# A change to a kernel

A Trainium2 kernel in raw Bass. Each change is traced through the code before it is run; then its result is given, and at the end why.

## The inputs

From the reference program:

~~~python
D_MODEL = 2048
BATCH = 1
SEQ = 512
DEPTH = 1
D_INNER = D_MODEL
GLA_WIDTH = D_INNER // 2
GLA_HEADS = 4
GLA_HEAD_V = GLA_WIDTH // GLA_HEADS
GLA_HEAD_K = GLA_HEAD_V // 2
GLA_KEY_WIDTH = GLA_HEADS * GLA_HEAD_K
GLA_LOWRANK = 16
GLA_TAU = 16.0
HGRN_WIDTH = D_INNER - GLA_WIDTH
HGRN_EXPAND = 128
HGRN_HEADS = HGRN_WIDTH // HGRN_EXPAND
HGRN_HEAD_V = HGRN_WIDTH // HGRN_HEADS
CHUNK = 64
EPS = 1e-6
SPLIT_SIZES = (GLA_KEY_WIDTH, GLA_KEY_WIDTH, GLA_WIDTH, GLA_WIDTH, GLA_LOWRANK,
               HGRN_WIDTH, HGRN_WIDTH, HGRN_WIDTH, HGRN_WIDTH)
D_PROJ = sum(SPLIT_SIZES)
kernel_name = "hymba_gla_hgrn2_parallel_layer"
_drawn_inputs = setup_inputs
def setup_inputs(seed: int = 0) -> dict:
    key = jax.random.key(seed)
    ks = jax.random.split(key, 12)
    f32 = jnp.float32
    x = jax.random.normal(ks[0], (BATCH, SEQ, D_MODEL), f32)
    norm_w = 1.0 + 0.02 * jax.random.normal(ks[1], (DEPTH, D_MODEL), f32)
    w_in = jax.random.normal(ks[2], (DEPTH, D_MODEL, D_PROJ), f32) * D_MODEL ** -0.5
    gla_w_up = jax.random.normal(ks[3], (DEPTH, GLA_LOWRANK, GLA_KEY_WIDTH), f32) * GLA_LOWRANK ** -0.5
    gla_b_up = 0.1 * jax.random.normal(ks[4], (DEPTH, GLA_KEY_WIDTH), f32)
    gla_norm_w = 1.0 + 0.02 * jax.random.normal(ks[5], (DEPTH, GLA_WIDTH), f32)
    hgrn_lb_logits = 0.5 * jax.random.normal(ks[6], (DEPTH + 1, HGRN_WIDTH), f32)
    hgrn_norm_w = 1.0 + 0.02 * jax.random.normal(ks[7], (DEPTH, HGRN_WIDTH), f32)
    w_out = jax.random.normal(ks[8], (DEPTH, D_INNER, D_MODEL), f32) * D_INNER ** -0.5
    final_norm_w = 1.0 + 0.02 * jax.random.normal(ks[9], (D_MODEL,), f32)
    return {"x": x, "norm_w": norm_w, "w_in": w_in, "gla_w_up": gla_w_up,
            "gla_b_up": gla_b_up, "gla_norm_w": gla_norm_w,
            "hgrn_lb_logits": hgrn_lb_logits, "hgrn_norm_w": hgrn_norm_w,
            "w_out": w_out, "final_norm_w": final_norm_w}
def setup_inputs(seed=0):
    import zlib
    import numpy as np
    out = dict(_drawn_inputs(seed))
    spreads = {}
    factors = {'gla_b_up': 3.589, 'gla_norm_w': 7.445, 'hgrn_norm_w': 7.912, 'final_norm_w': 2.786}
    for name, (base, spread) in spreads.items():
        noise = np.random.default_rng([zlib.crc32(name.encode()), seed]).standard_normal(out[name].shape)
        drawn = base * np.exp(spread * noise) if base else spread * noise
        out[name] = __import__('jax').numpy.asarray(drawn.astype(out[name].dtype))
    for name, factor in factors.items():
        out[name] = (out[name] * factor).astype(out[name].dtype)
    return out
~~~

## The kernel

This version passes the check below. Parts that the changes do not touch are left out, as marked.

~~~python
from contextlib import ExitStack
import concourse.bass as bass
from concourse import mybir
ALU = mybir.AluOpType
ACT = mybir.ActivationFunctionType
F32 = mybir.dt.float32
F32R = mybir.dt.float32r
U8 = mybir.dt.uint8
P = 128
T = 512
D = 2048
NT = T // P
KT = D // P
GLA_H, HG_H = 4, 8
LOWRANK = 16
# ... lines 16 to 18 left out
GW = 512
PK = 2
NP = KT // PK
RAW, SPL = 2, 4
LEAD = 3
C_GQ, C_GK, C_GV, C_GG = 0, 512, 1024, 2048
C_LR = 3072
C_HQ, C_HF, C_HI, C_HG = 3088, 4112, 5136, 6160
G_V, G_A, G_C, G_E, G_F, G_END = 0, 2, 4, 8, 12, 16
HP = NP // 2
LNEXP = "natural_log_exp_and_others"
QUAD = 4
LV = {3: 16, 4: 32, 5: 64}
NL, PACKED = 5, 4
NEXP, NARG = 9, 7
N_EXP, N_ARG = {3: 7, 4: 8, 5: 9}, {3: 5, 4: 6, 5: 7}
R_LOG, R_BUP, R_GNW, R_HNW, R_END = 0, 16, 20, 28, 36
# ... lines 36 to 42 stand in the diff
D_PRODUCTS = [("W", "A12", "B21"), ("X", "A11", "B11"), ("Y", "S1", "X1"), ("X", "S2", "X2"), ("Z", "A22", "X4"),
              ("X", "S3", "X3"), ("W", "S4", "B22")]
D_ADDS = (3, 5)
D_N, ND = G_C * NP, 4 * len(D_PRODUCTS)
def first_piece(G):
    return G * NP if isinstance(G, int) and G < G_C else G * NP + ND
F_N = first_piece(G_F)
HT = T // 2
OPERANDS = [("S1", 0), ("A11", 0), ("S3", 0), ("S2", 0), ("A11", 1), ("S3", 1), ("A12", 0), ("A22", 0), ("S4", 0),
            ("A12", 1), ("S1", 1), ("S2", 1), ("A22", 1), ("S4", 1)]
SUMS = [("S3", 0), ("S1", 0), ("S2", 0), ("S3", 1), ("S4", 0), ("S1", 1), ("S2", 1), ("S4", 1)]
PRODUCTS = [("Z", "A11"), ("W", "A12"), ("X", "A11"), ("Y", "S1"), ("X", "S2"), ("W", "A22"), ("Y", "S4"), ("X", "S3"),
            ("Z", "S2"), ("Y", "S1"), ("Z", "S3"), ("W", "A22"), ("Y", "S4"), ("X", "A12")]
ADDS_ON = (4, 6, 7, 8, 10, 12)
TAKEN_FIRST = {4: 2, 5: 1, 6: 3, 7: 4, 8: 0, 9: 6, 10: 8, 11: 5, 12: 9, 13: 7}
BLOCKS = {"B11": (0, 0), "B12": (0, 1), "B21": (1, 0), "B22": (1, 1)}
COPIED = [("X1", "B11"), ("X3", "B12"), ("X2", "B22"), ("X4", "B21")]
ADDED = [("X1", "B12"), ("X3", "B22"), ("X2", "X1"), ("X4", "X2")]
XS = [name for name, _ in COPIED]
# ... lines 62 to 67 left out
NPROD = len(PRODUCTS)
# ... lines 69 to 82 left out
def hymba_kernel(nc, x, norm_w, w_in, gla_w_up, gla_b_up, gla_norm_w, lb_logits, hgrn_norm_w, w_out,
                 final_norm_w, out):
    with ExitStack() as ctx:
        place = {}
        def sb(name, shape, dt=F32):
            place[name] = -(-nc.sbuf_base // 32) * 32
# ... lines 89 to 93 left out
        h_hi = sb("h_hi", [P, KT, T], F32R)
        h_lo = sb("h_lo", [P, KT, T], F32R)
# ... lines 96 to 98 left out
        feat = sb("feat", [P, 24, T])
        val = sb("val", [P, NT, 1024])
        bcum = sb("bcum", [P, T])
        gdec = sb("gdec", [P, T])
        ex_all = sb("ex", [P, 4 * T])
        ex = [ex_all[:, i * T:(i + 1) * T] for i in range(4)]
        eq4 = ex_all[:, 2 * T:2 * T + NT * QW]
        kl = [sb(f"kl{i}", [P, T]) for i in range(2)]
        ql = [sb("ql0", [P, T]), sb("ql1", [P, T // 2])]
# ... lines 108 to 110 left out
        att = sb("att", [P, T])
        state = sb("state", [P, 3 * P])
        vst = [sb(f"vst{i}", [P, NT, P]) for i in range(2)]
        sq_lo = sb("sq_lo", [P, T], F32R)
# ... lines 115 to 117 left out
        reset = sb("reset", [P, T], U8)
        mask0 = sb("mask0", [P, P], U8)
        mask_q = sb("mask_q", [P, 3, 2 * P // (4 * QUAD)], U8)
        mask16 = sb("mask16", [P, T // 2], U8)
# ... lines 122 to 128 left out
        cst = sb("cst", [P, 4])
        rsum = sb("rsum", [P, NT])
        rs = sb("rs", [P, 4 * NT])
        sums_at = place["feat"] + 16 * T * 4
        s_hi = nc.alloc_sbuf_tensor_at("s_hi", [P, 3, KT // 2, HT], F32R, offset=sums_at)
        s_lo = nc.alloc_sbuf_tensor_at("s_lo", [P, 3, KT // 2, HT], F32R, offset=sums_at + 3 * KT * HT * 2)
        t_sum = nc.alloc_sbuf_tensor_at("t_sum", [P, KT // 2, HT], F32, offset=sums_at + 5 * KT * HT * 2)
        y_low = nc.alloc_sbuf_tensor_at("y_low", [P, 2, D], F32, offset=sums_at + 6 * KT * HT * 2)
        y_w = nc.alloc_sbuf_tensor_at("y_w", [P, 2, GW], F32, offset=sums_at)
        fjunk = nc.alloc_sbuf_tensor_at("fjunk", [P, D // 2], F32, offset=place["sq_lo"])
        w_sum = nc.dram_tensor("w_sum", (3, len(XS), QP, P, PK, GW), F32, kind="Internal").ap()
        vd = nc.dram_tensor("vd", (16, P, NT, P), F32, kind="Internal").ap()
        d_at = {"S1": place["bcum"] + KT * HT * 4, "S2": place["bcum"], "S3": place["val"]}
        d_hi = {n: nc.alloc_sbuf_tensor_at(f"d_hi_{n}", [P, KT // 2, HT], F32R, offset=at) for n, at in d_at.items()}
        d_lo = {n: nc.alloc_sbuf_tensor_at(f"d_lo_{n}", [P, KT // 2, HT], F32R, offset=at + KT * HT * 2)
                for n, at in d_at.items()}
        d_hi["S4"], d_lo["S4"] = d_hi["S1"], d_lo["S1"]
# ... lines 146 to 151 stand in the diff
        st = ps("st")
        side = [sc[0], sc[1], po, st]
        xin = feat[:, 0:16, :].rearrange("p (t a) n -> p t (a n)", t=NT)
        nwb = feat[:, 16:20, :].rearrange("p a n -> p (a n)")
        nrow = val[0:1, 0:2, :].rearrange("p a n -> p (a n)")
        ones = kd[:, 0:P]
        sq_hi = lrw.rearrange("p k r -> p (k r)")
        junk = feat[:, 20:24, :].rearrange("p a n -> p (a n)")
        lr_raw = bcum[:, 0:KT * LOWRANK].rearrange("p (k r) -> p k r", k=KT)
        wup = ex[1]
        lr3 = sq_lo
        wup3 = sq_hi
        prow = ex[3]
        y = [y_low[:, 0, :], y_low[:, 1, :], feat[:, 0:4, :].rearrange("p a n -> p (a n)"),
             feat[:, 4:8, :].rearrange("p a n -> p (a n)")]
        fnb = feat[:, 12:16, :].rearrange("p a n -> p (a n)")
        banks = {"X": main[0:2], "Y": main[2:4], "Z": sc, "W": [po, st]}
        d_banks = {"X": main[0:2], "Y": main[2:4], "Z": sc, "W": [po, st]}
        d_t, d_u, *d_v = [feat[:, 16 + i, :].rearrange("p (a n) -> p a n", a=PK) for i in range(4)]
        def d_operand(name, n):
# ... lines 172 to 176 left out
            if name[1] == "2":
                ts = slice(HT, T)
# ... lines 179 to 183 left out
        def operand(name, b):
            t = slice(4 * b, 4 * b + 4)
            g, h = slice(8 + 4 * b, 12 + 4 * b), slice(0, HT)
            late = slice(HT, T)
            at = {"A11": (feat[:, t, h], h_hi[:, t, h], h_lo[:, t, h]),
# ... lines 189 to 194 left out
            return at[name]
# ... lines 196 to 226 left out
        mid_ok, ln_ok, s_step, norm_ok = sem("mid_ok"), sem("ln_ok"), sem("s_step"), sem("norm_ok")
# ... lines 228 to 255 left out
        def weight_piece(pair, name, q):
            if name in XS:
                return w_sum[pair, XS.index(name), q]
            kh, nh = BLOCKS[name]
            r0, c0 = (kh * KT // 2 + q * PK) * P, pair * D // 2 + nh * GW
            if pair == 2:
                c0 = C_HI + nh * GW
                return w_in[r0:r0 + PK * P, c0:c0 + GW].rearrange("(k p) n -> p k n", p=P)
            return w_out[r0:r0 + PK * P, c0:c0 + GW].rearrange("(k p) n -> p k n", p=P)
        def wait_bank(eng, G, c):
            if c < 3:
                eng.wait_ge(full, G * 3 + (c + 1))
            else:
                eng.wait_ge(piece_done, first_piece(G) + NP)
        def queries(l):
            return ql[0 if l in (0, PACKED) else 1]
        def values_in(at):
            return v_in if at["nx"] == 2 else vh_in
# ... lines 274 to 285 stand in the diff
            def group(src, col, G, pieces=range(NP)):
                for p in pieces:
                    n = first_piece(G) + p
                    s = p % RAW
                    last = QP if isinstance(G, int) and G == G_C and p < RAW else RAW
                    if not (isinstance(n, int) and n < RAW):
                        sp.wait_ge(lo_ok, n - last + 1)
                    rows = src[p * PK * P:(p + 1) * PK * P, bass.ds(col, GW)]
                    sp.dma_start(raw[:, s, :, :], rows.rearrange("(k p) n -> p k n", p=P)).then_inc(raw_in[s], 16)
            sp.dma_start(nrow, norm_w.rearrange("(o n) -> o n", o=1)).then_inc(nw_in, 16)
            def x_tile(t):
                sp.dma_start(xin[:, t, :], x[t * P:(t + 1) * P, :]).then_inc(x_in[t], 16)
            x_tile(0)
            group(w_in, C_GV, G_V, range(0, 2))
            x_tile(1)
            group(w_in, C_GV, G_V, range(2, 4))
            x_tile(2)
# ... lines 303 to 307 left out
            for d in range(ND):
# ... lines 309 to 316 left out
                elif q < RAW:
# ... lines 318 to 328 left out
            sp.wait_ge(norm_ok, 16)
            for t in range(2):
                sp.dma_start(y[t], x[t * P:(t + 1) * P, :]).then_inc(x2_in[t], 16)
            for f in range(NF):
# ... lines 333 to 339 left out
                elif idx == 1:
# ... lines 341 to 360 left out
        def _(pool):
# ... lines 362 to 381 left out
            s, m = LV[3], gdec[:, 0:T // 2]
# ... lines 383 to 421 left out
        def _(pe):
            def products(p, c, tokens_stationary):
                s = p % SPL
                cs = slice(c * P, (c + 1) * P)
                for kk in range(PK):
# ... lines 427 to 433 left out
                    for j, (a, b) in enumerate(pairs):
                        mm = pe.matmul(main[c][:, :], a, b, start=(k == 0 and j == 0), stop=(k == KT - 1 and j == 2))
                if c == 3:
                    mm.then_inc(piece_done, 1)
                elif p == NP - 1:
                    mm.then_inc(full, 1)
            def group(G, tokens_stationary, tasks=None, pieces=range(NP), before=lambda p: None):
                tasks = tasks or {}
                for p in pieces:
                    before(p)
                    pe.wait_ge(lo_ok, first_piece(G) + (p + 1))
                    for c in range(4):
                        if p == 0:
                            pe.wait_ge(free[c], G * 1)
                        products(p, c, tokens_stationary)
                        for f in tasks.get(4 * p + c, ()):
                            f()
            def by_tile(G, pieces, before=lambda p, c: None, after=lambda p, c: None):
                for c in range(4):
                    for p in pieces:
                        if c == 0:
                            pe.wait_ge(lo_ok, G * NP + (p + 1))
                        before(p, c)
                        products(p, c, True)
# ... lines 458 to 463 stand in the diff
                        mm = pe.transpose(st[:, c * P:(c + 1) * P], kd[:, c * P:(c + 1) * P], ident[:, :])
                    mm.then_inc(kT_ps, 1)
# ... lines 466 to 473 stand in the diff
                                    to, at, w = c % 2 * QW + b * QW // NB, c * QW + b * QW // NB, QW // NB
                                elif l == PACKED and b >= NB // 2:
                                    to = at = c * P + P // 2
                                    w = P // 2
# ... lines 478 to 484 stand in the diff
                        mm.then_inc(sc_ps, 1)
                    return f
                def update(xx):
                    def f():
                        if xx == 0:
                            pe.wait_ge(kT_ok, H + 1)
                        pe.wait_ge(values_in(at)[xx if nx == 2 else at["slot"]], at["loads"])
                        for c in range(3):
                            mm = pe.matmul(st[:, c * P:(c + 1) * P], kdT[:, c * P:(c + 1) * P], vs(xx)[:, c, :],
                                           start=True, stop=True)
                        mm.then_inc(u_ps, 1)
                    return f
                def outputs(xx):
                    def f():
                        pe.wait_ge(sc_ok, H * NL + NL)
                        pe.wait_ge(s_ok, X + (xx + 1))
                        if xx:
                            pe.wait_ge(po_read, at["n"] + 1)
                        elif not (isinstance(X, int) and X == 0):
                            pe.wait_ge(norm_ok, X * 1)
                        for c in range(NT):
                            cs = slice(c * P, (c + 1) * P)
                            mm = pe.matmul(po[:, cs], vs(xx)[:, c, :], att[:, cs], start=True, stop=(c == 0))
                            if c:
                                before = slice((c - 1) * P, c * P)
                                mm = pe.matmul(po[:, cs], state[:, before], qe[at["slot"]][:, before],
                                               start=False, stop=True)
                        mm.then_inc(o_ps, 1)
                    return f
                def meansq():
                    pe.wait_ge(sq_cut, H + 1)
                    pe.matmul(po[:, :], ones_r[:, :], sq_hi, start=True, stop=False)
                    pe.matmul(po[:, :], ones_r[:, :], sq_lo[:, :], start=False, stop=True).then_inc(ms_ps, 1)
                def vs(xx):
                    return vst[xx] if nx == 2 else vst_h[at["slot"]]
                todo = {}
                todo.setdefault(at["T"], []).append(transposes)
                for l in range(NL):
                    todo.setdefault(at["L"][l], []).append(level(l))
                for xx in range(nx):
                    todo.setdefault(at["U"][xx], []).append(update(xx))
                    todo.setdefault(at["O"][xx], []).append(outputs(xx))
                todo.setdefault(at["M"], []).append(meansq)
# ... lines 528 to 534 left out
            def transposes(t, half):
                pe.wait_ge(xn_ok, 2 * t + half + 1)
                for j in (2 * half, 2 * half + 1):
                    if t:
                        pe.wait_ge(xt_lo, 4 * (t - 1) + j + 1)
                    for k in range(4 * j, 4 * j + 4):
                        mm = pe.transpose(side[j][:, (k % 4) * P:(k % 4 + 1) * P], xin[:, t, k * P:(k + 1) * P],
                                          ident[:, :])
                    mm.then_inc(xt_ps, 1)
# ... lines 544 to 548 left out
            def after(p, c):
# ... lines 550 to 556 left out
                elif p == 1 and c < 3:
                    for half in range(2):
                        transposes(c + 1, half)
            def filler(n):
                for _ in range(n):
                    pe.transpose(main[1][:, 0:P], ident[:, :], ident[:, :])
            def low_rank():
                pe.wait_ge(lrw_ok, 1)
                for k in range(KT):
                    pe.matmul(st[0:2 * LOWRANK, :], lrw[:, k, :], h_hi[:, k, :], start=(k == 0), stop=False)
                    mm = pe.matmul(st[0:2 * LOWRANK, :], lrw[:, k, :], h_lo[:, k, :], start=False, stop=(k == KT - 1))
                mm.then_inc(lr_ps, 1)
            def parameters():
                pe.wait_ge(par_in, 64)
                pe.transpose(po[:, 0:R_END], prow[0:R_END, 0:P], ident[0:R_END, 0:R_END]).then_inc(par_ps, 1)
# ... lines 572 to 586 left out
            def d_piece(idx, q):
                bank, name, _ = D_PRODUCTS[idx]
                hi, lo = d_operand(name, q)
                for kk in range(PK):
                    for a in range(2):
                        ts = slice(a * P, (a + 1) * P)
                        for j, (left, right) in enumerate(((hi[:, kk, ts], w_hi[:, q, kk, :]),
                                                           (hi[:, kk, ts], w_lo[:, q, kk, :]),
                                                           (lo[:, kk, ts], w_hi[:, q, kk, :]))):
                            mm = pe.matmul(d_banks[bank][a][:, :], left, right,
                                           start=(q == 0 and kk == 0 and j == 0 and idx not in D_ADDS),
                                           stop=(q == QP - 1 and kk == PK - 1 and j == 2), skip_group_check=True)
                mm.then_inc(piece_done, 1)
            pe.wait_ge(z_abs, 4)
            pe.wait_ge(z_ok, 4)
            for idx, (_, name, _) in enumerate(D_PRODUCTS):
                if idx in (1, 2):
                    for c in (2 * idx - 2, 2 * idx - 1):
                        pe.wait_ge(free[c], G_C)
                if idx in D_ADDS:
                    pe.wait_ge(d_out, 1 + D_ADDS.index(idx))
                for q in range(QP):
                    if name[0] == "S":
                        pe.wait_ge(d_low, d_sum(name) + q + 1)
                    pe.wait_ge(lo_ok, D_N + idx * QP + q + 1)
                    d_piece(idx, q)
# ... lines 613 to 620 stand in the diff
            group(G_C + 1, False, head_tasks(gla_at(1) | earlier))
            for h in range(2):
                group(G_C + 2 + h, False, both(head_tasks(gla_at(2 + h) | shared), head_tasks(hg_at(0, h) | second)))
            def hg_pair(m):
# ... lines 625 to 631 stand in the diff
                group(i + G_E, False, hg_pair(i * 2 + 2))
            group(G_E + 2, False, hg_pair(6))
            group(G_E + 3, False)
            def out_piece(idx, q, halves=(0, 1), cols=slice(0, GW), other=None):
                bank, name = PRODUCTS[idx]
                for kk in range(PK):
                    k = q * PK + kk
                    for a in halves:
                        hi, lo = stationary(name, k, a)
                        for j, (left, right) in enumerate(((hi, w_hi[:, q, kk, cols]), (hi, w_lo[:, q, kk, cols]),
                                                           (lo, w_hi[:, q, kk, cols]))):
                            mm = pe.matmul(banks[other or bank][a][:, cols], left, right,
                                           start=(k == 0 and j == 0 and idx not in ADDS_ON),
                                           stop=(k == KT // 2 - 1 and j == 2), skip_group_check=True)
                return mm
            pe.wait_ge(norm_ok, 16)
            for idx in range(NPROD):
# ... lines 649 to 654 left out
                for q in range(QP):
# ... lines 656 to 660 left out
                    else:
                        mm = out_piece(idx, q, (0,))
            mm.then_inc(half_done, 1)
            for bank, cols in (("X", slice(0, GW // 2)), ("W", slice(GW // 2, GW))):
                pe.wait_ge(taken, 12)
                for q in range(QP):
                    mm = out_piece(NPROD - 1, q, (1,), cols, bank)
                mm.then_inc(half_done, 1)
        @block.scalar
        def _(act):
            step = Steps(act, a_step)
            def split(G, p):
                q = p + LEAD
                if isinstance(G, int) and G * NP + q >= G_END * NP:
                    return
                extra = (first_piece(G) - G * NP if isinstance(G, int) else ND) and QP // RAW * 16
                act.wait_ge(raw_in[q % RAW], G * (NP // RAW * 16) + extra + 16 * (q // RAW + 1))
                if not (isinstance(G, int) and G * NP + q < SPL):
# ... lines 679 to 691 left out
            def head(at, q_tile):
                H, X, nx, slot, n = at["H"], at["X"], at["nx"], at["slot"], at["n"]
# ... lines 694 to 702 left out
                def values():
                    for xx in range(nx):
                        to = vst[xx] if nx == 2 else vst_h[slot]
                        act.dma_start(to[:, :, :], vd[bass.ds(at["R"] + xx, 1), :, :, :].rearrange(
                            "o p c n -> p (o c) n")).then_inc(values_in(at)[xx if nx == 2 else slot], 16)
                def early():
                    e(2, ex[2][:, 0:3 * P], ex[2][:, 0:3 * P])
                    e(2, ex[3][:, 0:3 * P], bcum[:, P:T])
# ... lines 711 to 716 left out
                def quads():
                    e(4, kl[1][:, :], kl[1][:, :])
                    e(4, eq4, eq4)
                def keys():
                    act.wait_ge(kT_ps, H + 1)
                    act.activation(kdT[:, :], st[:, 0:3 * P], ACT.Copy).then_inc(kT_ok, 1)
                def take(xx):
                    def f():
                        act.wait_ge(o_ps, X + (xx + 1))
                        act.activation(feat[:, q_tile + xx, :], po[:, :], ACT.Copy)
                        if nx == 2 and xx == 0:
                            act.activation(sq_first[:, :], po[:, :], ACT.Square).then_inc(po_read, 1)
                            return
                        if nx == 1:
                            act.activation(sq_hi, po[:, :], ACT.Square).then_inc(o_ok, 1)
                            act.wait_ge(o_ok, H + 1)
                        act.activation(po[:, :], po[:, :], ACT.Square).then_inc(sq_ok, 1)
                        if nx == 2:
                            act.wait_ge(sq_sum, n + 1)
                            act.activation(sq_hi, po[:, :], ACT.Copy).then_inc(o_ok, 1)
                    return f
                def rstd():
                    act.wait_ge(ms_ps, H + 1)
                    act.activation(po[:, :], po[:, :], ACT.Ln, bias=cst[:, 0:1],
                                   scale=2.0 ** -LN_SHIFT / (P * nx)).then_inc(ln_ok, 1)
                    act.wait_ge(ln_ok, H + 1)
                    act.activation(po[:, :], po[:, :], ACT.Exp, bias=cst[:, 1:2], scale=-0.5).then_inc(rstd_ok, 1)
                return dict(decay=decay, early=early, values=values, level=level, quads=quads, keys=keys, take=take, rstd=rstd)
# ... lines 745 to 813 left out
            def values_out(half, c):
                def f():
                    act.wait_ge(free[c], G_V + half + 1)
                    act.dma_start(vd[4 * half:4 * half + 4, :, c, :].rearrange("x p n -> p x n"),
                                  val[:, c, half * GW:(half + 1) * GW].rearrange("p (x n) -> p x n", x=4)).then_inc(
# ... lines 819 to 834 left out
            def hi_tiles(need, slot, half, tile):
                def f():
                    act.wait_ge(d_out, need)
                    for a in range(2):
                        act.dma_start(vd[8 + 4 * half:12 + 4 * half, :, tile + a, :].rearrange("x p n -> p x n"),
                                      feat[:, slot + a, :].rearrange("p (x n) -> p x n", x=4)).then_inc(hi_out, 16)
                return f
            def copies(pieces, slot, bank):
                def f():
                    act.wait_ge(piece_done, D_N + pieces)
                    for a in range(2):
                        mm = act.activation(feat[:, slot + a, :], d_banks[bank][a][:, :], ACT.Copy)
                    mm.then_inc(d_copied, 1)
# ... lines 848 to 853 left out
            for d in range(LEAD, ND + LEAD):
# ... lines 855 to 867 left out
                if d - LEAD == 25:
                    gla_head(0)["early"]()
            def hg_head(m, u):
                return head(hg_at(m, u), m + (8 + u))
            def gla_steps(h, nxt=()):
                g = gla_head(h)
                lv = g["level"]
                todo = {0: [g["values"], g["early"]], 1: [g["quads"], g["keys"], lv(3)], 2: [lv(4), lv(5)],
                        4: [g["take"](0)], 5: [g["take"](1)], 7: [g["rstd"]]}
                if nxt:
                    todo[6] = [f for x in nxt for f in (x["values"], x["early"])]
                return todo
            def shared_steps(h):
# ... lines 881 to 883 left out
                nxt = [nxt["decay"]] * h + [nxt["values"], nxt["early"]]
                return {0: [g["quads"], g["keys"], a(3)], 1: [a(4), a(5)],
                        2: [s["decay"], s["values"], s["early"], g["take"](0)],
                        3: [g["take"](1)], 4: [s["quads"], s["keys"], b(3)], 5: [g["rstd"], b(4), b(5)],
# ... lines 888 to 899 left out
            def hg_pair(m, more=True):
                hs = [hg_head(m, u) for u in range(3 if more else 2)]
                todo = {}
                for u in range(2):
                    h, nxt, lv, z = hs[u], hs[u + 1:u + 2], hs[u]["level"], 4 * u
                    todo[z] = [h["quads"], h["keys"], lv(3)]
                    todo[z + 1] = [lv(4), lv(5)]
                    todo[z + 2] = [f for x in nxt for f in (x["decay"], x["values"], x["early"])] + [h["take"](0)]
# ... lines 908 to 916 left out
            def high(name, b):
                def f():
# ... lines 919 to 923 left out
                    value, hi, _ = operand(name, b)
# ... lines 925 to 997 left out
        def _(dve):
            step = Steps(dve, v_step)
            def split(G, p):
                q = p + LEAD
                if isinstance(G, int) and G * NP + q >= G_END * NP:
                    return
                dve.wait_ge(hi_ok, first_piece(G) + (q + 1))
                dve.tensor_tensor(w_lo[:, q % SPL, :, :], raw[:, q % RAW, :, :], w_hi[:, q % SPL, :, :],
                                  ALU.subtract).then_inc(lo_ok, 1)
            def group(G, tasks, take, first=0):
                for p in range(NP):
                    if p >= first:
                        split(G, p)
                    for f in tasks.get(p, ()):
                        f()
                for c in range(4):
                    wait_bank(dve, G, c)
                    take(c)
                for f in tasks.get("end", ()):
# ... lines 1017 to 1022 stand in the diff
                    return v[:, :, 0, :], v[:, :, 1, :]
                def groups(ap):
                    return ap.rearrange("p (b g r) -> p b g r", g=2, r=4 * QUAD)
                def later(ap, at, w):
                    v = ap.rearrange("p (b n) -> p b n", n=QW // NB)[:, :, at:at + 2 * w]
                    return v.rearrange("p b (g r) -> p b g r", r=w)
                def quad_args():
                    dve.wait_ge(qe_ok, H + 1)
                    b4 = bcum[:, :].rearrange("p (b r) -> p b r", r=QUAD)
                    dve.tensor_tensor(kl[1][:, :].rearrange("p (b r) -> p b r", r=QUAD),
                                      b4[:, :, QUAD - 1:QUAD].to_broadcast([P, T // QUAD, QUAD]), b4, ALU.subtract)
                    b = groups(bcum[:, :])
                    for v, (at, w) in enumerate(LATER):
                        ref = b[:, :, :, QUAD * v + QUAD - 1:QUAD * v + QUAD]
                        mm = dve.tensor_tensor(later(eq4, at, w), b[:, :, :, 4 * QUAD - w:],
                                               ref.to_broadcast([P, NT * NB, 2, w]), ALU.subtract)
                    mm.then_inc(arg_ok, 1)
                def quad_scale():
                    dve.wait_ge(exp_ok, H * NEXP + 6)
                    dve.tensor_tensor(kl[1][:, :], k, kl[1][:, :], ALU.mult)
                    for v, (at, w) in enumerate(LATER):
                        mm = dve.tensor_tensor(later(eq4, at, w), groups(q)[:, :, :, 4 * QUAD - w:],
                                               later(eq4, at, w), ALU.mult)
                    mm.then_inc(lvl_ok, 2)
                def arg(l):
                    s = LV[l]
                    bk, bq = halves(bcum[:, :], s)
                    ek, eq = halves(ex[EXL[l]][:, :], s)
                    ref = bk[:, :, s - 1:s].to_broadcast([P, T // (2 * s), s])
                    dve.wait_ge(lvl_ok, H * NL + (4 if l == 5 else 1))
                    dve.tensor_tensor(ek, ref, bk, ALU.subtract)
                    dve.tensor_tensor(eq, bq, ref, ALU.subtract).then_inc(arg_ok, 1)
                def scale(l):
                    s = LV[l]
                    dve.wait_ge(exp_ok, H * NEXP + N_EXP[l])
# ... lines 1058 to 1064 stand in the diff
                                          ALU.mult).then_inc(lvl_ok, 1)
                        return
                    def half(ap):
                        v = ap.rearrange("p (c h n) -> p c h n", h=2, n=P // 2)[:, :, l - PACKED, :]
                        return v.rearrange("p c (b s) -> p c b s", s=s)
                    def chunks(ap):
                        return ap.rearrange("p (c b) s -> p c b s", c=NT)
                    dve.tensor_tensor(half(kl[1][:, :]), chunks(kh), chunks(ek), ALU.mult)
                    mm = dve.tensor_tensor(half(queries(PACKED)[:, :]), chunks(qh), chunks(eq), ALU.mult)
                    if l > PACKED:
                        mm.then_inc(lvl_ok, 1)
                def scores(l):
                    if l:
                        dve.wait_ge(sc_ok, H * NL + l)
                    dve.wait_ge(sc_ps, H * NL + (l + 1))
                    dve.sem_inc(sc_seen, 1)
                    if l == 0:
                        dve.copy_predicated(
                            att[:, :].rearrange("p (c n) -> p c n", c=NT),
                            mask0[:, :].rearrange("p (o n) -> p o n", o=1).to_broadcast([P, NT, P]),
                            sc[0][:, :].rearrange("p (c n) -> p c n", c=NT)).then_inc(sc_ok, 1)
                    elif l in (1, 2):
# ... lines 1087 to 1093 stand in the diff
                                dve.sem_inc(sc_seen, 1)
                            dve.copy_predicated(to, seen.to_broadcast([P, 2 * NB, 2, w]),
                                                got).then_inc(quad_ok if v < 2 else sc_ok, 1)
                    elif l == 3:
                        s, m = LV[l], P - LV[l]
                        _, a = halves(att[0:m, :], s)
                        got = sc[1][0:m, 0:T // 2].rearrange("p (b s) -> p b s", s=s)
                        dve.copy_predicated(a, mask16[0:m, :].rearrange("p (b s) -> p b s", s=s),
                                            got).then_inc(sc_ok, 1)
                    else:
                        s = LV[PACKED]
                        for b in range(2):
                            to = att[2 * b * s:(2 * b + 1) * s, :].rearrange("p (c n) -> p c n", c=NT)
                            got = sc[l % 2][b * s:(b + 1) * s, :].rearrange("p (c n) -> p c n", c=NT)
                            dve.tensor_copy(to[:, :, (2 * b + 1) * s:(2 * b + 2) * s], got[:, :, b * s:(b + 1) * s])
                        s = P // 2
                        _, a = halves(att[0:s, :], s)
                        _, got = halves(sc[l % 2][s:P, :], s)
                        dve.tensor_copy(a, got).then_inc(sc_ok, 1)
                def args():
                    if nx == 1:
                        dve.wait_ge(g_ok, n + 1)
                    dve.tensor_tensor_scan(bcum[:, :], reset[:, :], gdec[:, :] if nx == 1 else feat[:, g_tile, :],
                                           0.0, ALU.mult, ALU.add).then_inc(arg_ok, 1)
                def ends():
# ... lines 1119 to 1128 left out
                def early():
                    if nx == 1:
# ... lines 1131 to 1135 left out
                    dve.tensor_tensor(qe[slot][:, :], q[:, P:T], ex[3][:, 0:3 * P], ALU.mult)
                    dve.tensor_copy(dec[:, slot, :], ex[3][:, 0:2 * P].rearrange("p (c n) -> p c n", c=2)[:, :, P - 1]).then_inc(qe_ok, 1)
                    quad_args()
                    dve.wait_ge(exp_ok, H * NEXP + 3)
                    dve.tensor_tensor(kl[0][:, :], k, ex[1][:, :], ALU.mult)
# ... lines 1141 to 1143 left out
                def states(xx):
                    def f():
                        dve.wait_ge(u_ps, X + (xx + 1))
                        dve.tensor_copy(state[:, 0:P], st[:, 0:P]).then_inc(s_step, 1)
                        for c in (1, 2):
                            dve.wait_ge(s_step, (X + xx) * 2 + c)
                            dve.scalar_tensor_tensor(out=state[:, c * P:(c + 1) * P], in0=state[:, (c - 1) * P:c * P],
                                                     scalar=dec[:, slot, c - 1:c], in1=st[:, c * P:(c + 1) * P],
                                                     op0=ALU.mult, op1=ALU.add).then_inc(s_step if c == 1 else s_ok, 1)
                    return f
                def cut():
                    dve.wait_ge(sq_ok, H + 1)
                    if nx == 2:
                        dve.tensor_tensor(po[:, :], po[:, :], sq_first[:, :], ALU.add).then_inc(sq_sum, 1)
                        dve.wait_ge(o_ok, H + 1)
                        dve.wait_ge(sq_sum, n + 1)
                    dve.tensor_tensor(sq_lo[:, :], po[:, :], sq_hi, ALU.subtract).then_inc(sq_cut, 1)
                def norm():
                    dve.wait_ge(rstd_ok, H + 1)
                    for xx in range(nx):
                        o = feat[:, q_tile + xx, :]
                        dve.scalar_tensor_tensor(out=o, in0=o, scalar=par[:, bass.ds(at["R"] + (R_GNW + xx), 1)],
                                                 in1=po[:, :], op0=ALU.mult, op1=ALU.mult).then_inc(norm_ok, 1)
                def of(f):
                    return lambda l: lambda: f(l)
                return dict(quads=quad_scale, args=args, ends=ends, early=early, norm=norm, states=states, cut=cut, arg=of(arg),
# ... lines 1170 to 1214 left out
            def values(half):
                def f(c):
                    dve.tensor_copy(val[:, c, bass.ds(half * GW, GW)], main[c][:, :]).then_inc(free[c], 1)
# ... lines 1218 to 1220 left out
            step(dve.tensor_copy(par[:, :], po[:, 0:R_END]))
# ... lines 1222 to 1275 left out
            def d_take(pieces, copied, outs):
                def f():
                    dve.wait_ge(piece_done, D_N + pieces)
                    dve.wait_ge(d_copied, copied)
                    for slot, bank, sign in outs:
                        for a in range(2):
                            o = feat[:, slot + a, :]
                            mm = dve.tensor_tensor(o, o, d_banks[bank][a][:, :], sign)
                    mm.then_inc(d_out, 1)
# ... lines 1285 to 1289 left out
            todo = {8: [d_take(8, 1, [(12, "X", ALU.add)])],
                    13: [again, d_build("S4", 0)], 15: [d_cut("S4", 0), d_build("S4", 1)],
                    16: [d_take(16, 2, [(14, "X", ALU.subtract)])], 18: [d_cut("S4", 1), d_build("S4", 2)],
                    20: [d_cut("S4", 2), d_build("S4", 3)], 22: [d_cut("S4", 3)],
                    25: [gla_head(0)["args"], gla_head(0)["ends"]],
                    24: [d_take(24, 4, [(16, "X", ALU.subtract), (18, "X", ALU.add)])]}
            for d in range(LEAD, ND + LEAD):
                if d < ND:
                    idx, q = d // QP, d % QP
                    dve.wait_ge(hi_ok, D_N + d + 1)
                    dve.tensor_tensor(w_lo[:, q, :, :], raw[:, q % RAW, :, :] if idx == 0 else wslot(q),
                                      w_hi[:, q, :, :], ALU.subtract).then_inc(lo_ok, 1)
                else:
                    split(G_C, d - ND - LEAD)
                for f in todo.get(d - LEAD, ()):
                    f()
            dve.wait_ge(d_out, 2)
            d_take(ND, 4, [(14, "W", ALU.add)])()
            step(dve.memset(att[:, :], 0.0))
            def hg_head(m, u):
                return head(hg_at(m, u), m + (T_HQ + u), m + (T_HF + u), None)
# ... lines 1311 to 1318 stand in the diff
                    todo[7] = [x["early"] for x in nxt] + todo[7]
                return todo
            def shared_steps(h):
                g, s = gla_head(2 + h), hg_head(0, h)
# ... lines 1323 to 1330 stand in the diff
                        6: [nxt["args"], cp2(3), cp2(4), nxt["ends"], nxt["early"], s["cut"]], "end": [s["norm"]]}
            group(G_C, gla_steps(0), lambda c: None)
            group(G_C + 1, gla_steps(1, [gla_head(2)]), lambda c: None)
            group(G_C + 2, shared_steps(0), lambda c: None)
            group(G_C + 3, shared_steps(1), lambda c: None)
            def hg_pair(m, more=True):
                hs = [hg_head(m, u) for u in range(3 if more else 2)]
                todo = {}
# ... lines 1339 to 1346 stand in the diff
                return todo
            def gates(e):
                def f(c):
                    dve.wait_ge(gate_ok, e * 4 + (c + 1))
                    dve.wait_ge(norm_ok, e * 4 + (c + 1) if isinstance(e, int) else 10)
                    o = feat[:, e * 4 + c, :]
                    dve.tensor_tensor(o, o, main[c][:, :], ALU.mult).then_inc(free[c], 1)
                return f
            with dve.Fori(0, 2) as i:
                group(i + G_E, hg_pair(i * 2 + 2), gates(i))
            group(G_E + 2, hg_pair(6, False), gates(2))
            def low(name, b):
                def f():
                    value, hi, lo = operand(name, b)
                    dve.wait_ge(op_hi, op_count(name, b))
                    dve.tensor_tensor(lo, value, hi, ALU.subtract).then_inc(op_lo, 1)
                return f
            def summed(name, b):
                t, g = slice(4 * b, 4 * b + 4), slice(8 + 4 * b, 12 + 4 * b)
                a11, a21, a12, a22 = feat[:, t, 0:HT], feat[:, t, HT:T], feat[:, g, 0:HT], feat[:, g, HT:T]
                def f():
# ... lines 1368 to 1371 left out
                    elif name == "S1":
# ... lines 1373 to 1375 left out
                    elif name == "S2":
# ... lines 1377 to 1395 left out
            def take(idx):
                def f():
# ... lines 1398 to 1400 left out
                    for half, quarter, sign in TAKES[idx]:
                        for a in range(2):
# ... lines 1403 to 1406 left out
                            mm = dve.tensor_tensor(o, o, banks[PRODUCTS[idx][0]][a][:, :],
                                                   ALU.add if sign > 0 else ALU.subtract)
                    mm.then_inc(taken, 1)
# ... lines 1410 to 1454 left out
            def weigh_beside(t, n=0, cols=slice(0, GW)):
                at = slice(D // 2 + cols.start, D // 2 + cols.stop)
                dve.wait_ge(half_taken, t + n + 1)
                step(dve.tensor_tensor(y_w[:, t, cols], y[t][:, at], fnb[:, at], ALU.mult))
# ... lines 1459 to 1490 left out
def kernel(x, norm_w, w_in, gla_w_up, gla_b_up, gla_norm_w, hgrn_lb_logits, hgrn_norm_w, w_out, final_norm_w):
# ... lines 1492 to 1494 left out
    given = {
        "x": np.asarray(x).reshape(T, D), "norm_w": np.asarray(norm_w).reshape(D),
# ... lines 1497 to 1503 left out
    arrays, args = {}, {}
    for name, a in given.items():
        a = np.ascontiguousarray(a)
        arrays[f"in_{name}"] = a
        args[name] = nc.dram_tensor(f"in_{name}", a.shape, mybir.dt.from_np(a.dtype), kind="ExternalInput").ap()
    args["out"] = nc.dram_tensor("out_y", (T, D), F32, kind="ExternalOutput").ap()
    hymba_kernel(nc, **args)
    r = run_bass_kernel_spmd(nc, [arrays], core_ids=[0])
    return r.results[0]["out_y"].reshape(1, T, D)
~~~

## The check

Each version is built for the chip and then run in the instruction-level simulator with its race detector on. The run must end, and the outputs must be finite and agree with the reference within bounds. A version can fail by a data race, a semaphore race, a deadlock, NaN or inf, wrong values, a read of memory that it has not written, or a refusal by the build. The simulator fills memory that was never written with NaN and refuses most reads of bytes that still belong to an earlier tile.

## Change 1, to the kernel above

~~~diff
--- before.py
+++ after.py
@@ -36,7 +36,7 @@
 NB, BW = 4, P // 4
 LATER = [(0, 3 * QUAD), (6 * QUAD, 2 * QUAD), (10 * QUAD, QUAD)]
 QW = P * 3 // 2
-KL = [0, 1, 1, 0, 1]
+KL = [0, 1, 1, 2, 1]
 T_HQ, T_HF, T_GA = 8, 16, 20
 LN_SHIFT = 2
 D_SUMS = {"S1": ("A21", "A22"), "S2": ("S1", "A11"), "S3": ("A11", "A21"), "S4": ("S2", "A12")}
@@ -146,6 +146,7 @@
         vst_h = [nc.alloc_sbuf_tensor_at(f"vst_h{i}", [P, NT, P], F32, offset=place["val"] + i * T * 4)
                  for i in range(2)]
         sq_first = nc.alloc_sbuf_tensor_at("sq_first", [P, T], F32, offset=place["val"] + 2 * T * 4)
+        kl.append(nc.alloc_sbuf_tensor_at("kl2", [P, T], F32, offset=place["val"] + 3 * T * 4))
         main = [ps(f"main{c}") for c in range(4)]
         sc = [ps("sc0"), ps("sc1")]
         po = ps("po")
@@ -274,12 +275,13 @@
         GLA_AT = [dict(H=0, X=0), dict(H=1, X=2), dict(H=2, X=4), dict(H=4, X=7)]
         HG_AT = [dict(H=3, X=6), dict(H=5, X=9)]
         def gla_at(h):
-            return dict(GLA_AT[h], R=2 * h, nx=2, slot=0, loads=16 * (h + 1), n=h)
+            return dict(GLA_AT[h], R=2 * h, nx=2, slot=0, loads=16 * (h + 1), n=h, quads_in=po)
         def hg_at(m, u):
             if isinstance(m, int) and m + u < 2:
-                return dict(HG_AT[m + u], R=8 + m + u, nx=1, slot=1, loads=16 * (m + u + 1), n=m + u)
+                return dict(HG_AT[m + u], R=8 + m + u, nx=1, slot=1, loads=16 * (m + u + 1), n=m + u,
+                            quads_in=sc[0])
             return dict(H=m + (4 + u), X=m + (8 + u), R=m + (8 + u), nx=1, slot=u % 2,
-                        loads=m * 8 + 32 * u, n=m + u)
+                        loads=m * 8 + 32 * u, n=m + u, quads_in=po)
         block = ctx.enter_context(nc.Block())
         @block.sync
         def _(sp):
@@ -458,6 +460,7 @@
                         after(p, c)
             def head_tasks(at):
                 H, X, nx = at["H"], at["X"], at["nx"]
+                into = [sc[0], sc[1], at["quads_in"], sc[1], sc[0]]
                 def transposes():
                     pe.wait_ge(kd_ok, H + 1)
                     for c in range(3):
@@ -466,8 +469,10 @@
                 def level(l):
                     def f():
                         pe.wait_ge(lvl_ok, H * NL + (l + 1))
-                        if l >= 2:
+                        if l > 2 or l == 2 and into[l] is sc[0]:
                             pe.wait_ge(sc_ok, H * NL + (l - 1))
+                        elif l == 2 and not (isinstance(X, int) and X == 0):
+                            pe.wait_ge(norm_ok, X * 1)
                         for c in ((2 * l - 2, 2 * l - 1) if l in (1, 2) else range(NT)):
                             for b in range(NB):
                                 if l in (1, 2):
@@ -478,7 +483,7 @@
                                 else:
                                     w = BW // 2 if l == 3 else BW
                                     to = at = (c * NB + b) * w
-                                mm = pe.matmul(sc[l % 2][b * BW:(b + 1) * BW, to:to + w],
+                                mm = pe.matmul(into[l][b * BW:(b + 1) * BW, to:to + w],
                                                kl[KL[l]][:, c * P + b * BW:c * P + (b + 1) * BW],
                                                (eq4 if l in (1, 2) else queries(l))[:, at:at + w],
                                                start=True, stop=True)
@@ -613,8 +618,8 @@
             pe.wait_ge(d_out, 3)
             def both(a, b):
                 return {z: a.get(z, []) + b.get(z, []) for z in a | b}
-            alone = dict(T=7, L=[9, 12, 12, 16, 16], U=[13, 22], O=[19, 24], M=28)
-            shared = dict(T=0, L=[1, 4, 4, 8, 8], U=[3, 12], O=[11, 15], M=20)
+            alone = dict(T=7, L=[12, 12, 12, 16, 16], U=[13, 22], O=[19, 24], M=28)
+            shared = dict(T=0, L=[4, 4, 4, 8, 8], U=[3, 12], O=[11, 15], M=20)
             second = dict(T=17, L=[18, 21, 21, 25, 25], U=[20], O=[28], M=31)
             earlier = alone | dict(U=[13, 20], O=[19, 22], M=26)
             group(G_C, False, head_tasks(gla_at(0) | alone))
@@ -625,7 +630,7 @@
                 todo = {}
                 for u in range(2):
                     z = 16 * u
-                    todo |= head_tasks(hg_at(m, u) | dict(T=z, L=[z + 1, z + 4, z + 4, z + 8, z + 8], U=[z + 3],
+                    todo |= head_tasks(hg_at(m, u) | dict(T=z, L=[z + 4, z + 4, z + 4, z + 8, z + 8], U=[z + 3],
                                                           O=[z + 11], M=z + 15 - u))
                 return todo
             with pe.Fori(0, 2) as i:
@@ -1017,6 +1022,7 @@
                     f()
             def head(at, q_tile, k_tile, g_tile):
                 H, X, nx, slot, n = at["H"], at["X"], at["nx"], at["slot"], at["n"]
+                quads_in = at["quads_in"]
                 q, k = feat[:, q_tile, :], feat[:, k_tile, :]
                 def halves(ap, s):
                     v = ap.rearrange("p (b two s) -> p b two s", two=2, s=s)
@@ -1058,7 +1064,7 @@
                     kh, _ = halves(k, s)
                     _, qh = halves(q, s)
                     ek, eq = halves(ex[EXL[l]][:, :], s)
-                    keys, _ = halves(kl[0][:, :], s)
+                    keys, _ = halves(kl[2][:, :], s)
                     if l == 3:
                         dve.tensor_tensor(keys, kh, ek, ALU.mult)
                         dve.tensor_tensor(queries(l)[:, 0:T // 2].rearrange("p (b s) -> p b s", s=s), qh, eq,
@@ -1087,7 +1093,7 @@
                         half = slice((l - 1) * T // 2, l * T // 2)
                         for v, (at, w) in enumerate(LATER):
                             to = groups(att[:, half])[:, :, :, 4 * QUAD - w:]
-                            got = later(sc[l % 2][:, 0:2 * QW], at, w)
+                            got = later((sc[1] if l == 1 else quads_in)[:, 0:2 * QW], at, w)
                             seen = mask_q[:, v, :].rearrange("p (b g r) -> p b g r", g=2, r=1)
                             if v:
                                 dve.wait_ge(quad_ok, H * 4 + 2 * (l - 1) + v)
@@ -1311,8 +1317,8 @@
             def gla_steps(h, nxt=()):
                 g = gla_head(h)
                 ar, sl, cp = g["arg"], g["scale"], g["scores"]
-                todo = {0: [g["args"], g["ends"]] * (h > 0) + [g["early"]], 1: [g["quads"], ar(4), cp(0), sl(3), ar(5)],
-                        2: [cp(1), cp(2), sl(4), g["states"](0), sl(5)],
+                todo = {0: [g["args"], g["ends"]] * (h > 0) + [g["early"]], 1: [g["quads"], ar(4), sl(3), ar(5)],
+                        2: [cp(0), cp(1), cp(2), sl(4), g["states"](0), sl(5)],
                         3: [cp(3), cp(4)], 5: [g["states"](1), g["cut"]], 7: [g["norm"]]}
                 if nxt:
                     todo[6] = [f for x in nxt for f in (x["args"], x["ends"])]
@@ -1323,8 +1329,8 @@
                 nxt = gla_head(3) if h == 0 else hg_head(2, 0)
                 ar, sl, cp = g["arg"], g["scale"], g["scores"]
                 ar2, sl2, cp2 = s["arg"], s["scale"], s["scores"]
-                return {0: [g["quads"], ar(4), cp(0), sl(3), ar(5)],
-                        1: [cp(1), cp(2), sl(4), g["states"](0), sl(5)],
+                return {0: [g["quads"], ar(4), sl(3), ar(5)],
+                        1: [cp(0), cp(1), cp(2), sl(4), g["states"](0), sl(5)],
                         2: [s["args"], cp(3), cp(4), s["ends"]], 3: [g["states"](1), s["early"], g["cut"]],
                         4: [s["quads"], ar2(4), cp2(0), sl2(3), ar2(5)],
                         5: [cp2(1), cp2(2), sl2(4), s["states"](0), sl2(5), g["norm"]],
@@ -1339,8 +1345,8 @@
                 for u in range(2):
                     h, nxt, z = hs[u], hs[u + 1:u + 2], 4 * u
                     ar, sl, cp = h["arg"], h["scale"], h["scores"]
-                    todo[z] = [h["quads"], ar(4), cp(0), sl(3), ar(5)]
-                    todo[z + 1] = [cp(1), cp(2), sl(4), h["states"](0), sl(5)]
+                    todo[z] = [h["quads"], ar(4), sl(3), ar(5)]
+                    todo[z + 1] = [cp(0), cp(1), cp(2), sl(4), h["states"](0), sl(5)]
                     todo[z + 2] = ([x["args"] for x in nxt] + [cp(3), cp(4)]
                                    + [f for x in nxt for f in (x["ends"], x["early"])] + [h["cut"]])
                     todo[z + 3 if u == 0 else "end"] = [h["norm"]]
~~~

### Trace

1. Hunks in order.
- `KL[3]` goes from 0 to 2.
- `kl2` [P,T] F32 is placed at `val`+6144 and appended to `kl`.
- `gla_at`/`hg_at` gain `quads_in`: `po` for GLA heads and later HGRN heads, `sc[0]` for HGRN heads 0 and 1.
- `head_tasks` gets `into`; level 2 now waits on `norm_ok` where it writes `po`.
- The matmul output becomes `into[l]`.
- `L` slots for level 0 move 9→12, 1→4 and z+1→z+4.
- In `head`, `scale` writes `kl[2]`, and `scores(2)` reads `quads_in`.
- The DVE lists move `cp(0)` one step later in GLA, shared and pair steps.

2. Bytes of `kl2`. `val` is 4·1024·4 = 16384 B per partition. `vst_h0` holds 0–2047, `vst_h1` 2048–4095, `sq_first` 4096–6143 and `kl2` 6144–8191, so these are disjoint. The overlay `d_hi["S3"]` covers 0–8191 (8·256·4). Could PE still be reading S3 at the first `kl2` write? S3 is product index 5, pieces 20–23. DVE passes `d_take(24, …)`, which waits `piece_done` at `D_N + 24`, and then `d_take(ND…)`, before head 0's `sl(3)`. Closed.

3. Is all of `kl2` written before it is read? `scale(3)` writes only `keys, _ = halves(kl[2][:, :], s)`: 16 of each 32 columns. Level 3 reads `kl[KL[l]][:, c * P + b * BW:c * P + (b + 1) * BW]`, all 32. The old `kl[0]` had been fully written by `early` (`k * ex[1]`); `kl[2]` has no such writer. The odd halves therefore hold what the bytes last held. S3's k indices 6 and 7 (1024 B each) are exactly bytes 6144–8191, and its last quarter was written and consumed by the S3 product. The contents are finite numbers, not NaN.

4. Do those junk keys reach `att`? Keys are the stationary operand, so junk columns become junk output rows. `scores(3)` uses `copy_predicated` with `mask16`, whose construction is left out. Before the change the odd rows were also unwanted products (the level-0 scaled keys against 16-block queries), so the mask must already reject them for right values; junk rows do not mix into other rows of a matmul. The values stay finite in `sc[1]`.

5. End of life of `kl2`. `s_hi` starts at feat slot 16; slots 16–23 take 16384 B, so its third plane (16384–24575) covers `vst_h0`, `vst_h1`, `sq_first` and `kl2`. The last head's PE `outputs` reads `vst_h[1]` after level 3 on the in-order matmul stream, so a writer of that plane safe for `vst_h` is also after the `kl2` read. The lines that fill `s_hi` are left out.

6. Reuse of `kl2` between heads: next head's `sl(3)` follows this head's `cp(3)`, which waits `sc_ps` at `H * NL + 4`. Shared case: `cp(3)` at DVE step 2, `sl2(3)` at step 4. Pair: `cp(3)` at z+2, next `sl(3)` at z+4. PE reads are complete each time.

7. Why could `sl(3)` not precede `cp(0)` before? It overwrote `kl[0]`, read by level 0. It now writes `kl[2]` and `ql[1]`; level 0 uses `ql[0]`. `sl(4)` overwrites `kl[1]` and `ql[0]`, read by levels 0–2, but still follows `cp(0), cp(1), cp(2)`. `ar(5)` waits `lvl_ok` at 5H+4: early 1, quads 2, `sl(3)` 1. The count holds.

8. Score banks. Level 3 writes `sc[1]` after `sc_ok` ≥ 5H+2, meaning `scores(1)` has read it. Level 4 writes `sc[0]` after 5H+3, meaning `scores(0)` (and `scores(2)` when in `sc[0]`) is done. Level 2 in `sc[0]` still waits 5H+1. `scores(4)` reads `sc[0]` and level 4 writes `sc[0]`; `scores(2)` reads `quads_in`, matching `into[2]`.

9. Is `po` free at level 2? For X>0 PE waits `norm_ok` ≥ X. GLA heads add 2 and HGRN heads 1: H1 needs 2, H2 needs 4, H4 needs 7 (6 plus HGRN 0), and pair m=2 needs 10 (8+2). Each is exactly all earlier norms, the last readers of `po`. The head's own `outputs(0)` waits all five `sc_ok`, so `scores(2)` has read `po` first. The PSUM collision rule in the Trainium skill asks for a semaphore by bank, and these supply it.

10. Head 0 has no norm wait. The last user is `d_take(ND, 4, [(14, "W", ALU.add)])`, reading `po` on DVE; PE's `d_out` ≥ 3 is reached already by the take at 24, so that wait does not cover it. Level 2 also waits `lvl_ok` ≥ 3, raised by `quad_scale` on DVE, after that take. The Trainium skill gives VectorE a strict FIFO queue; the increment comes after the `po` read. There are also ACT exponentials in between (`exp_ok`). Ordered.

11. Deadlock through the earlier norm wait. H1: PE task 12 of `G_C+1`; norm 0 is DVE step 7 of `G_C`, after meansq at PE task 28. H2: task 4 of `G_C+2`; norm at step 7 of `G_C+1`, fed by M=26. H4: task 4 of `G_C+3`; HGRN 0's norm is at "end" of `G_C+2`, needing only PE's finished group. LEAD 3 has already cut pieces 0–2 of the new group, so PE can reach task 4 (p=1), and the norm does not need PE beyond it. HGRN 0 (H3) would have met GLA 2's norm only at DVE step 5, but keeps `sc[0]`.

12. Pairs: u=0's meansq is task 15 and norm DVE step 3; u=1's level 2 is task 20. u=1's meansq is 30, norm at "end"; the next group's level 2 is at task 4. The gates before "end" need banks of a group PE has finished. `X * 1` with a loop X is already the form used in `outputs`.

13. Moved `cp(0)`: GLA DVE step 2 waits level 0 at PE task 12 (p=3, piece 3). `split(G, 2)`, cutting piece 5, has run before, so piece 3 is ready. Shared step 1 and pair steps 1/5 match PE tasks 4/20. No cycle.

14. PE operands: `po` rows b·32…b·32+31, columns below 2·192 = 384, inside one bank, `start=True`, no accumulation open there. Legal.

15. Weighing: the riskiest access is level 2 into `po`, closed by `pe.wait_ge(norm_ok, X * 1)` and, for head 0, `lvl_ok`. Second is the unwritten half of `kl2`, closed by S3's earlier bytes and the `mask16` predicate. The remaining doubt is in left-out mask and alias lines. The forecast is a pass.

Verdict before the run: it passes the check (chance of passing: 84 in 100).

### Result

The version read memory that it had not written, or went out of bounds.

~~~text
RuntimeError: Attempt to read data for sbuf tensor kl2_64 (id: 61) accessed memory that's potentially conflicting with
  - d_hi_S3_57 (line 142, 
~~~

## Trying a fix

Step 3 found it: `scale(3)` fills 16 of each 32 columns of `kl2`, level 3 reads all 32. The refused tensor is `kl2_64`; the remaining bytes still belong to `d_hi_S3_57`, and the message is cut after line 142. Their finiteness does not help; as long as level 3 reads all 32, they must be written once through `kl2`.

~~~diff
--- before.py
+++ after.py
@@ -1312,4 +1312,5 @@
             dve.wait_ge(d_out, 2)
             d_take(ND, 4, [(14, "W", ALU.add)])()
+            dve.memset(kl[2][:, :], 0.0)
             step(dve.memset(att[:, :], 0.0))
             def hg_head(m, u):
~~~

The memset claims all of `kl2` after `d_take(ND, ...)` has waited for the S3 products, and before head 0's `sl(3)`. Later heads rewrite only the even halves, so the odd ones stay zero. The existing `step` on `att` follows it on the same engine, so no semaphore count changes. What remains is risk the first error hid: level 2 in `po`, and the left-out lines that later fill `s_hi` over these bytes. Chance of passing: 85 in 100.

The patched version passed the check.

The run confirms that writing `kl2` whole before head 0 ends the refused read, and that no second fault shows in the check; the patched version was not run on a chip. The patch cures the fault and keeps every line of the change, for one added VectorE memset outside the loop. No printed line shows the same slip elsewhere: `scale(4)` and `scale(5)` together fill `kl[1]`.

## Why change 1 failed

The rule comes from the check's text: the simulator refuses most reads of bytes that still belong to an earlier tile, whatever finite values they hold.

Before the change level 3 read `kl[0]`, which `early` had written whole with `k * ex[1]`; that full write protected the 32-column read.

On a chip only the checker likely objects (not run). A stationary column feeds its own output row, the old bytes are finite S3 data, and the patched version has zeros in those columns at level 3 and gives right values, so nothing useful depends on them.

The trace in hindsight. Step 3 reached the place and misjudged it. It states that `kl[2]` has no full writer, names S3 as the owner of the leftover bytes, and then closes with "The contents are finite numbers, not NaN."

That tests only for memory never written. The check has a second clause, and `kl2` and `d_hi_S3` are separate allocations over the same bytes. Step 2 had the overlap and settled only the write order against PE's reads of S3; ownership of the half left unwritten was not asked about. That same order is what lets the patched version place its memset after the S3 products.

Step 4 then argued about `mask16` and `att`, which bears on values and not on the read itself. Step 15 listed the unwritten half as closed "by S3's earlier bytes", the very fact that the message reports. The recounted sizes in steps 2, 3 and 5 hold.

To carry over. When a buffer is moved to a new allocation laid over an older tensor, compare the columns its writers fill with the columns each reader takes. Under this checker most reads of an unwritten remainder that still belongs to the older tensor are refused though it holds finite old data, even if the result is masked later.
